# A change to a kernel

A Trainium2 kernel in raw Bass. Each change is traced through the code before it is run; then its result is given, and at the end why.

## The inputs

From the reference program:

~~~python
D_MODEL = 1024
BATCH = 1
SEQ = 512
DEPTH = 2
GRID_W = 64
N_MEM = 256
HEAD_DIM = 64
N_BRANCH = 4
BRANCH_WIDTH = D_MODEL // N_BRANCH
IN_WIDTH = 9 * BRANCH_WIDTH
RET_HEADS = BRANCH_WIDTH // HEAD_DIM
RET_CHUNK = 128
ROPE_THETA = 10000.0
POOL_WINDOWS = (2, 4, 8, 16)
POOL_GROUPS = len(POOL_WINDOWS)
POOL_GROUP_DIM = BRANCH_WIDTH // POOL_GROUPS
NA_HEADS = BRANCH_WIDTH // HEAD_DIM
NA_WIN_ROWS = 8
NA_WIN_COLS = 16
NA_QBLOCK_COLS = 16
NA_KBLOCK_COLS = 2 * NA_QBLOCK_COLS
MEM_HEADS = BRANCH_WIDTH // HEAD_DIM
FF_HIDDEN = -(-8 * D_MODEL // (3 * 256)) * 256
NEG_INF = -1e30
EPS = 1e-6
MEM_LEN = 256
NORM_EPS = 1e-6
BLOCK = 128
SWA_HEADS = 8
SWA_KV_HEADS = 2
SWA_WINDOW = 128
MLA_HEADS = 8
MLA_Q_RANK = 384
MLA_KV_RANK = 256
MLA_NOPE_DIM = 64
MLA_ROPE_DIM = 32
MLA_V_DIM = 64
A_Q = SWA_HEADS * HEAD_DIM
A_KV = SWA_KV_HEADS * HEAD_DIM
EVEN_IN = A_Q + 2 * A_KV + MLA_Q_RANK + MLA_KV_RANK + MLA_ROPE_DIM
DIL_HEADS = D_MODEL // HEAD_DIM
X_HEADS = 4
def setup_inputs(seed=0):
    out = dict(first_inputs(seed))
    for name, value in second_inputs(seed + 1).items():
        if name != "x":
            out[name + "_2"] = value
    return out
def setup_inputs(seed=0):
    import zlib
    import numpy as np
    out = dict(_drawn_inputs(seed))
    spreads = {}
    factors = {'norm_mem_g': 8.0,
     'ret_norm_g': 6.57,
     'pool_scale': 4.115,
     'na_q_norm_g': 8.0,
     'na_k_norm_g': 8.0,
     'na_rpb': 8.0,
     'mem_q_norm_g': 8.0,
     'mem_k_norm_g': 8.0,
     'norm_ffn_g': 2.91,
     'l0_mix_norm_2': 8.0,
     'l0_sinks_2': 64.0,
     'l0_q_norm_2': 8.0,
     'l0_kv_norm_2': 8.0,
     'l0_x_norm_2': 8.0,
     'l0_mem_norm_2': 8.0,
     'l0_ffn_norm_2': 8.0,
     'l1_mix_norm_2': 8.0,
     'l1_x_norm_2': 8.0,
     'l1_mem_norm_2': 8.0,
     'l1_ffn_norm_2': 25.116,
     'final_norm_2': 7.848}
    for name, (base, spread) in spreads.items():
        noise = np.random.default_rng([zlib.crc32(name.encode()), seed]).standard_normal(out[name].shape)
        drawn = base * np.exp(spread * noise) if base else spread * noise
        out[name] = __import__('jax').numpy.asarray(drawn.astype(out[name].dtype))
    for name, factor in factors.items():
        out[name] = (out[name] * factor).astype(out[name].dtype)
    return out
~~~

## The kernel

This version passes the check below. Parts that the changes do not touch are left out, as marked.

~~~python
from contextlib import ExitStack, contextmanager
import numpy as np
import concourse.bass as bass
from concourse import mybir
F32 = mybir.dt.float32
F32R = mybir.dt.float32r
I32 = mybir.dt.int32
ACT = mybir.ActivationFunctionType
ALU = mybir.AluOpType
AX_X = mybir.AxisListType.X
P = 128
D = 1024
S = 512
MEM = 256
HD = 64
KT = D // P
ST = S // P
MT = MEM // P
# ... lines 19 to 29 left out
RW, RA, RD = 4, 4, 2
# ... lines 31 to 33 left out
    at = 0
# ... lines 35 to 47 left out
def chunk_counts():
    ffn = sum(2 * g + KT for g in GROUPS)
    block1 = 24 + 5 * KT + KT + ffn
    even = 20 + KT + 16 + ffn
# ... lines 52 to 64 stand in the diff
class Counts:
    def __init__(self):
        self.n = {}
# ... lines 68 to 70 left out
    def take(self, name):
        i = self.n.get(name, 0)
        self.n[name] = i + 1
        return i
    def at(self, name, i):
        return i + 1 + CREDIT.get(name, 0) + self.loop.get(SAME.get(name, name), 0)
    def last(self, name):
        return self.at(name, self.n.get(name, 0) - 1)
# ... lines 79 to 83 left out
    def repeat(self, eng, times, per):
        first = dict(self.n)
# ... lines 86 to 100 left out
class Signalled:
    def __init__(self, ins, order):
        self.ins, self.order = ins, order
    def then_inc(self, sem, by):
        self.ins.then_inc(sem, by)
        self.order.last, self.order.item = sem, None
        self.order.count(sem)
    def release(self, pa_done, i):
        self.ins.then_inc(pa_done[i % RA], 1)
        self.order.last, self.order.item = pa_done[i % RA], i
class InOrder:
    def __init__(self, eng, counts, nc):
        self.eng, self.counts, self.last, self.item = eng, counts, None, None
        self.vector, self.scalar = nc.vector, nc.scalar
    def count(self, sem):
        given = self.counts.given
        given[sem.name] = given.get(sem.name, 0) + 1
# ... lines 118 to 120 left out
    def wait(self):
        if self.last and self.item is not None:
            self.eng.wait_ge(self.last, self.counts.bank(self.item)[1])
        elif self.last:
            c, name = self.counts, self.last.name
            self.eng.wait_ge(self.last, c.given[name] + CREDIT.get(name, 0) + c.loop.get(SAME.get(name, name), 0))
# ... lines 127 to 153 left out
class Phase:
    def __init__(self, kind, pairs, out, params=None, layer=0):
        self.kind, self.pairs, self.out, self.params, self.layer = kind, pairs, out, params or {}, layer
# ... lines 157 to 177 left out
        return p if self.kind in ("mem", "cross") else p % 2
    def key_tiles(self, i):
        if self.kind in ("dil", "mla"):
# ... lines 181 to 184 left out
    def values(self, vbuf, p, j, kt):
# ... lines 186 to 197 left out
        return vbuf[:, a:a + HD]
    def prepare(self, p):
        return [(self, p, what) for what in self.pieces()]
    def pieces(self):
        return {"dil": ("Cq", "Rq", "Ck", "Rk", "Cv", "Tv"), "cross": ()}[self.kind]
# ... lines 203 to 218 stand in the diff
        [(na, 1, "Nk"), (RET, 0, "Cq")],
        [(RET, 0, "Rq"), (RET, 0, "Ck")],
        [(RET, 0, "Rk"), (RET, 0, "Cg"), (RET, 0, "X")],
        [(RET, 1, "D")],
        [(RET, 1, "X"), (RET, 1, "Cq")],
        [(RET, 1, "Rq"), (RET, 1, "Ck")],
        [(RET, 1, "Rk"), (na, 1, "Cv")],
# ... lines 226 to 234 left out
def second(swa, mla):
    beside = [
        [(LAT, 4, "L")],
        [(swa, 1, "Cq")],
        [(swa, 1, "Rq"), (LAT, 0, "L"), (LAT, 0, "Vs")],
        [(LAT, 0, "V"), (LAT, 1, "L")],
        [(LAT, 2, "L"), (LAT, 0, "NV")],
        [(swa, 2, "Cq"), (LAT, 0, "Qs")],
        [(swa, 2, "Rq"), (swa, 3, "Cq"), (LAT, 0, "Q")],
# ... lines 244 to 271 stand in the diff
    tiles = [(ph, p, a) for ph in phases for p in range(ph.pairs) for a in range(len(ph.tiles))]
    for s in range(0, len(tiles) + 4, 2):
        if s < len(tiles):
            for what in "SN":
                for one in (s, s + 1):
                    yield (what, *tiles[one])
        for one in beside[s // 2]:
            yield ("piece", *one)
        for what, behind in (("T", 2), ("O", 4)):
# ... lines 281 to 291 left out
def schedule(ph, after=()):
# ... lines 293 to 306 left out
        for what, behind in (("T", 2), ("O", 4)):
# ... lines 308 to 310 left out
def build(nc, dram):
    ctx = ExitStack()
    with ctx:
        def sb(name, shape, dt=F32):
            return ctx.enter_context(nc.sbuf_tensor(name, shape, dt))
        def sem(name):
            return ctx.enter_context(nc.semaphore(name))
# ... lines 318 to 323 left out
        w_hi, w_lo = sb("w_hi", [P, RW, 1024], F32R), sb("w_lo", [P, RW, 1024], F32R)
# ... lines 325 to 336 left out
        vbuf = sb("vbuf", [P, 2048])
        work = sb("work", [P, 8, S])
        sm, pr, pt, sg = work[:, 0:4], work[:, 0:5], work[:, 5:7], work[:, 4:8]
        tabs = sb("tabs", [P, S])
        rope = sb("rope", [P, 4, S])
        mats = sb("mats", [P, 5, P])
        ident, blockones, ones, swap64, swap96 = (mats[:, k] for k in range(5))
        par = sb("par", [P, NCOL])
# ... lines 345 to 350 stand in the diff
        acc = qs[:, 1]
        band, band_keys, band_values = mrg[:, 5, 0:2 * P], mrg[:, 6], mrg[:, 7]
        latent_root = (qbuf[:, 3], vbuf[:, S:2 * S])
        mem_sq = b_all[:, KT + 4:KT + 8].rearrange("p a n -> p (a n)").rearrange("p (k n) -> p k n", n=MEM)
        mem_temps = (kbuf[:, 3, 0:MEM], kbuf[:, 3, MEM:2 * MEM])
        mem2_raw = vbuf[:, :].rearrange("p (k n) -> p k n", n=MEM)
        mem2_hl = tuple(m_hi[:, 4 * k:4 * k + 4].rearrange("p a n -> p (a n)").rearrange("p (k n) -> p k n", n=MEM)
# ... lines 358 to 361 left out
        early_values = mrg[:, 2:4].rearrange("p a n -> p (a n)")
        mem2_flat = mrg[:, 4:8].rearrange("p a n -> p (a n)")
        rooted_turns = sq
        rm_early, early_temps = mrg[:, 5, MEM:2 * MEM], (mrg[:, 4, 0:MEM], mrg[:, 4, MEM:2 * MEM])
# ... lines 366 to 368 left out
        turned = work[:, 7]
# ... lines 370 to 380 left out
        pa = [ctx.enter_context(nc.psum_tensor(f"pa{i}", [P, S], F32)) for i in range(RA)]
# ... lines 382 to 385 left out
        turn = sem("pool_turn")
        wsplit = sem("wsplit")
        cdone = sem("cdone")
# ... lines 389 to 393 left out
        pa_full = sem("pa_full")
        pa_done = [sem(f"pa_done{b}") for b in range(RA)]
# ... lines 396 to 417 left out
        rm_full = sem("rm_full")
# ... lines 419 to 432 left out
        def wait_read(eng, n, i):
            b, count = n.bank(i)
            eng.wait_ge(pa_done[b], count)
# ... lines 436 to 438 left out
        def _(sp):
            sp.dma_start(par[:], dram["par"]).then_inc(const_in, 16)
            def load(at, row):
                if at >= RR:
                    sp.wait_ge(wsplit, at - RR + 1)
                sp.dma_start(raw[:, at % RR], dram["w"][row]).then_inc(loaded[at % RR], 16)
            def load_halves(at, row, half):
# ... lines 446 to 451 stand in the diff
                    first += 1
                if last % RR:
                    straight(first, last - 1, ahead)
                    return load(last - 1, last - 1 + ahead)
                with sp.Fori(first // RR, last // RR) as i:
                    for j in range(RR):
                        sp.wait_ge(wsplit, (i - 1) * RR + j + 1)
                        sp.dma_start(raw[:, j], dram["w"][bass.ds(i * RR + j + ahead, 1)].rearrange("a p n -> (a p) n"))\
                          .then_inc(loaded[j], 16)
            load(0, FRONT[0])
            for k in range(KT):
                if k == KT // 2:
                    load(1, FRONT[1])
                sp.dma_start(x[:, k], dram["x"][:, k]).then_inc(x_in[k], 16)
            sp.dma_start(mraw, dram["mem"]).then_inc(aux_in[6], 16)
            sp.dma_start(mats[:], dram["mats"]).then_inc(mats_in, 16)
            n_front = len(FRONT)
            missing = 24 + 5 * KT - n_front
            for l in range(2):
# ... lines 471 to 487 stand in the diff
                pool.wait_ge(loaded[j % RR], (i * (RW // RR) + j // RR + 1) * 16)
                if not first:
                    pool.wait_ge(cdone, (i - 1) * RW + j + 1)
                pool.sem_inc(turn, 1)
                for at in (0, 512):
                    half = slice(at, at + 512)
                    ins = nc.gpsimd.tensor_scalar(w_hi[:, j, half], raw[:, j % RR, half], 1.0, 1.0, ALU.mult, ALU.mult)
# ... lines 495 to 511 left out
        def _(pe):
            n = Counts()
            mm = nc.tensor.matmul
            def next_chunk():
                c = n.take("cdone")
                if c:
                    pe.wait_ge(wsplit, n.at("wsplit", c))
                return c % RW
# ... lines 520 to 522 left out
            def bank_a():
                i = n.take("pa_done")
                wait_read(pe, n, i - RA)
                return pa[i % RA]
# ... lines 527 to 530 left out
            def products(out, weights, acts, first=True, last=True, hold=None, waits=None):
                k_n = len(weights)
                for k in range(k_n):
                    if waits:
                        waits(k)
# ... lines 536 to 545 left out
            H = (h_hi, h_lo)
            B = (b_hi, b_lo)
            MN = (mn_hi, mn_lo)
            EARLY = (mne_hi, mne_lo)
            def act_tile(src, k, cols=slice(None)):
                return src[0][:, k, cols], src[1][:, k, cols]
            def linear(bank, src=H, k_n=KT, k_0=0, width=S, slot=None, w_0=0, hold=None, waits=None):
                s = next_chunk() if slot is None else slot
                split, n.late_split = n.late_split, None
                inside, n.inside = n.inside, []
# ... lines 556 to 562 stand in the diff
                    if starts:
                        wait_first_chunk(k)
                    if split:
                        pe.wait_ge(split_full, split - (k_n - 1 - k))
                    elif own:
                        own(k)
                ins = products(bank[:, 0:width], [w_tile(s, w_0 + k) for k in range(k_n)],
                               [act_tile(src, k_0 + k) for k in range(k_n)], hold=hold, waits=waits)
                assert not inside
                if split and not starts:
# ... lines 573 to 578 stand in the diff
                    i = n.take("sq_used")
                    pe.wait_ge(sq_full, n.at("sq_full", i))
                    mm(bank[:, 0:width], mat, sq[:, i % 2, 0:width], start=(k == 0), stop=(k == k_n - 1))\
# ... lines 582 to 587 left out
            def stream_norm(final=False):
# ... lines 589 to 593 left out
                def sum_up():
# ... lines 595 to 597 left out
                    mm(bank[:, :], ones, pair2[:, last % 2], start=False, stop=True).then_inc(acc_used, 1)
# ... lines 599 to 602 left out
            def rot(mat):
# ... lines 604 to 606 left out
                n.take("pd_full")
                mm(bank[:, :], mat, qs[:, i], start=True, stop=True).then_inc(pd_full, 1)
                return n.take("qk_full")
# ... lines 610 to 616 stand in the diff
                n.qs_item[n.qs_n % 2] = n.n["pa_done"] - 1
                n.qs_n += 1
            def piece(ph, p, what):
                if what in ("Cq", "Ck"):
                    linear(bank_a()).then_inc(cdone, 1)
                    if ph.kind == "cross":
# ... lines 623 to 642 stand in the diff
                    linear(bank_a()).then_inc(cdone, 1)
                elif what == "Cv":
                    linear(bank_a()).then_inc(cdone, 1)
# ... lines 646 to 665 stand in the diff
                elif what == "Rr":
                    n.inside.append(lambda: rot(swap96))
                elif what in ("Qs", "Vs"):
                    pass
                elif what in ("Q", "V"):
                    k_n = 3 if what == "Q" else 2
                    bank = bank_a()
# ... lines 673 to 676 left out
                    ins.then_inc(pa_full, 1)
# ... lines 678 to 684 left out
                elif what == "U":
# ... lines 686 to 690 left out
                    for i in (2 * p, 2 * p + 1):
# ... lines 692 to 697 left out
                        if i < ST - 1:
                            n.take("pa_full")
                            ins.then_inc(pa_full, 1)
# ... lines 701 to 722 left out
                elif what == "Tv":
                    wait_read(pe, n, n.vt_item)
                    for first, last in ((0, 4), (4, 7)) if ph.kind == "na" else ((0, 4),):
                        bank = bank_a()
                        wide = HD if ph.kind == "na" else P
# ... lines 728 to 731 left out
                        ins.then_inc(pa_full, 1)
                elif what in ("Cg", "L"):
                    linear(bank_a()).then_inc(cdone, 1)
                elif what == "Cm":
                    s = next_chunk()
                    if p == 0:
                        pe.wait_ge(split_full, n.latents["NQ"])
                    for j in range(2):
# ... lines 740 to 742 left out
                        ins.then_inc(pa_full, 1)
                    linear(bank_a(), B, 2, 6, slot=s, w_0=6).then_inc(cdone, 1)
# ... lines 745 to 752 left out
            def run(steps):
                base, two = {}, []
                for what, ph, p, a in steps:
# ... lines 756 to 760 left out
                    if what == "S":
                        if a == 0:
                            if (ph.kind, p) in n.ready:
                                pe.wait_ge(qk_full, n.at("qk_full", n.ready.pop((ph.kind, p))))
# ... lines 765 to 767 left out
                            if ph.kind == "cross" and p == 0:
                                for item in n.cross_items:
                                    wait_read(pe, n, item)
# ... lines 771 to 780 left out
                    elif what == "T":
# ... lines 782 to 788 left out
                        ins.then_inc(pa_full, 1)
                    elif what == "O":
# ... lines 791 to 794 left out
                        wait_read(pe, n, base[ph.kind, p, a])
# ... lines 796 to 813 left out
            def retention():
                item = {}
                for i in range(2 * ST + 1):
                    if i < 2 * ST:
                        p, kt = divmod(i, ST)
                        if kt == 0:
                            pe.wait_ge(qk_full, n.at("qk_full", n.ready.pop(("ret", p))))
# ... lines 821 to 829 left out
                    if i >= 1:
# ... lines 831 to 833 left out
                        pe.wait_ge(pd_done, n.at("pd_done", item[i - 1, 1]))
# ... lines 835 to 857 left out
            def residual(src, k_n=KT, prepare=False, each=False):
# ... lines 859 to 864 left out
                with n.repeat(pe, 2, per):
                    for m in range(4):
                        waits = (lambda k: pe.wait_ge(split_full, split - KT + 1 + k)) if each and m == 0 else None
                        linear(bank_d(), src, k_n, hold=lambda: pe.wait_ge(split_full, split), waits=waits)\
# ... lines 869 to 871 left out
            def ffn(last=False, memory2_next=False):
                stream_norm()
                for number, g in enumerate(GROUPS):
                    def up():
                        linear(bank_a()).then_inc(cdone, 1)
                        n.take("late")
                        linear(bank_d()).then_inc(cdone, 1)
# ... lines 879 to 889 left out
                    if ends and memory2_next:
# ... lines 891 to 893 left out
                        mm(bank[:, 0:MEM], ones, mem2_flat[:, 0:MEM], start=True, stop=True).then_inc(pa_full, 1)
# ... lines 895 to 920 left out
            def memory(ph):
                steps = memory_steps(ph.pairs) if ph.layer else early_memory_steps()
                if ph.layer:
# ... lines 924 to 930 stand in the diff
                        piece(ph, m, what)
                        continue
# ... lines 933 to 948 stand in the diff
            pe.wait_ge(set_up, 1)
            for _ in range(12):
                mm(pd[0][:, 0:P], par[:, 0:P], par[:, 0:P], start=True, stop=True)
            def first_memory_root():
                bank = bank_a()
                pe.wait_ge(mem_sq_full, KT)
                for k in range(KT):
                    ins = mm(bank[:, 0:MEM], ones, mem_sq[:, k], start=(k == 0), stop=(k == KT - 1))
                n.take("pa_full")
                ins.then_inc(pa_full, 1)
            for k in range(KT):
                prepared()
            for l in range(2):
                stream_norm()
# ... lines 963 to 969 stand in the diff
                    if l == 0 and k == 3:
                        first_memory_root()
                    piece(*one)
                assert n.n.get("pd_done", 0) % RD == 0
                run(front(mem, na))
# ... lines 975 to 979 left out
            linear(bank_a()).then_inc(cdone, 1)
            note_qs()
            swa, mla = Phase("swa", 4, 0), Phase("mla", 4, 4)
# ... lines 983 to 1017 left out
        def _(act):
# ... lines 1019 to 1024 left out
            def full_a(by_chunk, sums=False):
                i = n.take("pa_done")
                if by_chunk:
                    act.wait_ge(cdone, n.last("cdone"))
                elif sums:
                    for _ in range(sums):
                        k = n.take("summed")
                    act.wait_ge(sq_used, n.at("sq_used", k))
                else:
                    act.wait_ge(pa_full, n.at("pa_full", n.take("pa_full")))
                return i
            def take_a(out, fn=ACT.Copy, by_chunk=True, view=None, **kw):
                if by_chunk:
                    n.take("cdone")
                i = full_a(by_chunk)
                src = pa[i % RA][:, :] if view is None else view(pa[i % RA])
                f(out, src, fn, **kw).release(pa_done, i)
                return i
            def square(src, width=S):
                i = n.take("sq_used")
                act.wait_ge(sq_used, n.free("sq_used", i, 2))
                f(sq[:, i % 2, 0:width], src, ACT.Square).then_inc(sq_full, 1)
            def root(out, size, width=S, k_n=1):
# ... lines 1048 to 1051 left out
                f(out, out, ACT.Exp, scale=-0.5).then_inc(rs_full, 1)
            def hi(dst, src, scale=1.0):
                n.take("split_full")
                f(dst, src, ACT.Copy, scale=scale).then_inc(hi_full, 1)
# ... lines 1056 to 1059 left out
            def exact_root(out, i, width=S, kept=mean, size=D):
# ... lines 1061 to 1065 left out
                f(out, out, ACT.Exp, scale=-0.5).then_inc(rs_full, 1)
            def root_and_square(r, r2, mean_square, scale, **kw):
# ... lines 1068 to 1070 left out
                return f(r2, r, ACT.Square, scale=1.0 if not kw else (0.5 * scale) ** 0.5).then_inc(rs_full, 1)
# ... lines 1072 to 1099 left out
            def head_root(user, width=S):
# ... lines 1101 to 1103 left out
                g = n.take("root")
                i = full_a(False, 1)
                root_and_square(pair2[:, g % 2, 0:width], head_mean[g % 2][:, 0:width], pa[i % RA][:, 0:width], 1.0 / HD,
                                bias=epst[:, 0:1])
# ... lines 1108 to 1113 stand in the diff
                    if ph.kind == "cross":
                        not_here()
                    elif ph.kind in ("na", "mem"):
                        n.take("qk_full")
                        wait_read(act, n, not_here())
                        square(qbuf[:, ph.q_slot(p, 0)] if what == "Cq" else kbuf[:, ph.k_slot(p, 0)])
                    else:
                        to_qs(scale)
                elif what == "Km":
                    n.take("qk_full")
# ... lines 1124 to 1133 stand in the diff
                    act.wait_ge(root_kept, 16)
                    act.wait_ge(dt_part, n.at("dt_part", n.take("dt")))
                    chain(f(lg[:, 1, :], lg[:, 0, :], ACT.Exp, scale=-1.0))
# ... lines 1137 to 1141 left out
                elif what in ("Cv", "Cp"):
                    not_here()
                elif what == "Cg":
                    n.silu.append(not_here())
                elif what in ("Nq", "Nk"):
                    head_root(n.take("turned"), MEM if (ph.kind, what) == ("mem", "Nk") else S)
                elif what == "Md":
                    for k, h in enumerate((h_hi, h_lo)):
# ... lines 1150 to 1160 stand in the diff
                    take_a(vbuf[:, (p % 2) * 512:(p % 2) * 512 + 512], by_chunk=False)
                elif what == "Tv":
                    at = (p % 2) * 1024
                    take_a(vbuf[:, at:at + 512], by_chunk=False)
                    take_a(vbuf[:, at + 512:at + 896], by_chunk=False, view=lambda b: b[:, 0:384])
                elif what == "L":
                    n.latents[p] = not_here()
# ... lines 1168 to 1196 left out
                elif what == "Cm":
# ... lines 1198 to 1202 left out
                    f(kbuf[0:HD, ph.k_slot(p, 0)], bank[0:HD, :], ACT.Copy).then_inc(kcopy, 1)
# ... lines 1204 to 1213 left out
            def run(steps):
                banks = 0
                for what, ph, p, a in steps:
# ... lines 1217 to 1227 left out
                    if what == "S":
# ... lines 1229 to 1235 left out
                        ins = f(pr[:, g % 5, 0:kn * P], src, ACT.Exp, bias=nm[:, g % 4:g % 4 + 1],
                                scale=1.0 if bare else -1.0, accum_out=ls[:, g % 4:g % 4 + 1])
# ... lines 1238 to 1348 left out
                for k in tiles:
                    hi(mn_hi[:, k], mraw[:, k], col(name, k))
            def memory(ph, name):
# ... lines 1352 to 1364 stand in the diff
                act.dma_start(dst, src).then_inc(s, 16)
            def load_mem(name, to=mraw):
                n.take("mem_in")
                load(to, dram[name], aux_in[6])
# ... lines 1369 to 1379 left out
            for l in range(2):
# ... lines 1381 to 1383 left out
                    for k in range(KT):
                        f(mem_sq[:, k], mraw[:, k], ACT.Square).then_inc(mem_sq_full, 1)
                    act.wait_ge(mem_sq_full, KT)
# ... lines 1387 to 1393 stand in the diff
                if l == 0:
                    act.wait_ge(rm_full, 1)
                    load(kept_root, rm_a, root_kept)
                run(front(mem, na))
                load(count, dram["count"], aux_in[3])
                load(poolw, dram["poolw"][l], aux_in[1])
# ... lines 1400 to 1410 left out
                def sines(number):
# ... lines 1412 to 1415 left out
                    if number == 1:
                        act.wait_ge(aux_in[6], 16 * n.n["mem_in"])
                        for k in range(KT):
                            f(mem2_hl[0][:, k], mem2_raw[:, k], ACT.Copy, scale=col("b0_mem", k)).then_inc(mem2_hi, 1)
                        for at in (0, 1024):
                            f(mem2_flat[:, at:at + 1024], vbuf[:, at:at + 1024], ACT.Square).then_inc(mem2_sq, 1)
# ... lines 1422 to 1433 left out
            swa, mla = Phase("swa", 4, 0), Phase("mla", 4, 4)
# ... lines 1435 to 1446 left out
            def cross_and_ffn(l):
                cross = Phase("cross", 4, 4, layer=l)
# ... lines 1449 to 1465 left out
        def _(dve):
# ... lines 1467 to 1478 left out
            def to_t(make, width=S):
                g = n.take("t_full")
                make(t[:, g % 2, 0:width]).then_inc(t_full, 1)
# ... lines 1482 to 1510 left out
            def of_memory(dst, rm):
                n.take("cdone")
                dve.wait_ge(cdone, n.last("cdone"))
                i = n.take("pa_done")
                v.tensor_tensor(dst, pa[i % RA][:, 0:MEM], rm, ALU.mult).release(pa_done, i)
# ... lines 1516 to 1540 left out
            def late_a(dst):
# ... lines 1542 to 1544 left out
                v.tensor_tensor(dst, pa[i % RA][:, :], rx[:, :], ALU.mult).then_inc(late, 1)
            def rooted(dst, grouped=False, scale=None):
# ... lines 1547 to 1549 left out
                src, root = pa[i % RA][:, :], rx[:, :]
                if grouped:
                    src, root = by_column_group(src), by_column_group(root)
# ... lines 1553 to 1575 left out
            def note_a(k=1, is_qs=False):
                for _ in range(k):
                    n.take("pa_done")
                if is_qs:
                    n.qs_item[n.qs_n % 2] = n.n["pa_done"] - 1
                    n.qs_n += 1
            def head_normed(out, gain, width=S):
# ... lines 1583 to 1587 left out
                v.scalar_tensor_tensor(out, rope[:, 3, 0:width], 1.5, out, ALU.subtract, ALU.mult).then_inc(qk_full, 1)
# ... lines 1589 to 1591 left out
            def piece(ph, p, what):
                if what in ("Cq", "Ck"):
                    if ph.kind in ("na", "mem"):
                        rooted(qbuf[:, ph.q_slot(p, 0)] if what == "Cq" else kbuf[:, ph.k_slot(p, 0)],
                               ph.kind == "na")
                    elif ph.kind == "cross":
                        rooted(qbuf[:, p], scale=float(P) ** -0.5)
                    else:
                        n.take("cdone")
                        note_a(1, True)
                elif what == "Cv":
# ... lines 1603 to 1611 stand in the diff
                elif what == "G":
                    l = n.take("rates")
                    dec = par[:, COLS[f"a{l}_decf"]:COLS[f"a{l}_decf"] + 8]
# ... lines 1615 to 1629 left out
                elif what == "Rq":
                    if ph.kind == "mla":
                        roped(qbuf[0:96, ph.q_slot(p, 0)], slice(0, 96), 2, with_root=False).then_inc(qk_full, 1)
# ... lines 1633 to 1636 left out
                elif what == "Rq2":
                    roped(qbuf[0:96, ph.q_slot(p, 1)], slice(0, 96), 2, with_root=False).then_inc(qk_full, 1)
# ... lines 1639 to 1643 left out
                elif what == "Nk":
                    wide = MEM if ph.kind == "mem" else S
                    head_normed(kbuf[:, ph.k_slot(p, 0), 0:wide], ph.params["k"], wide)
                elif what in ("Md", "Rc"):
                    pass
                elif what == "Mk":
# ... lines 1650 to 1659 stand in the diff
                    n.take("cdone")
                    note_a(1, True)
                elif what == "Rr":
                    roped(kbuf[HD:96, 0], slice(HD, 96), 2).then_inc(qk_full, 1)
                elif what in ("Qs", "Vs"):
                    pass
                elif what in ("Q", "V"):
                    note_a()
                elif what in ("NQ", "NV"):
# ... lines 1669 to 1676 left out
                    for k in tiles:
                        gain = col("b0_qn", k) if k < 3 else col("b0_kvn", k - 3)
                        one = k + up, to_t(lambda o: scaled(o, crope[:, k], gain, r)), out
# ... lines 1680 to 1710 left out
            def run(steps):
                gs = {}
                for what, ph, p, a in steps:
# ... lines 1714 to 1740 left out
                    elif what == "N":
                        g = gs[ph.kind, p, a]
                        one = slice(g % 4, g % 4 + 1)
# ... lines 1744 to 1770 left out
            def retention(l):
                first = n.n["pv_done"]
                dve.wait_ge(pv_done, n.at("pv_done", first - 1))
                for i in range(2 * ST + 1):
                    if i < 2 * ST:
# ... lines 1776 to 1779 left out
                        if i >= 2:
                            dve.wait_ge(pv_done, n.at("pv_done", first + 2 * (i - 2) + 1))
# ... lines 1782 to 1815 left out
            def pool_steps(l):
# ... lines 1817 to 1822 left out
                for m in range(2):
# ... lines 1824 to 1826 left out
                    base = lambda rows, a, b: flat(m, a, b, rows)
# ... lines 1828 to 1878 left out
            def ffn(next_name, between=None, beside=None):
                stream_norm()
                for number, g in enumerate(GROUPS):
                    def up(j):
# ... lines 1883 to 1894 left out
                        else:
                            one = bass.ds(j, 1)
# ... lines 1897 to 1940 left out
            def memory(ph, name):
                if ph.layer:
                    memory_norm(name)
                stream_norm()
# ... lines 1945 to 1954 stand in the diff
            chain(v.memset(epst[:, 1:2], 1.0))
            dve.wait_ge(const_in, 16)
            for b in range(RA):
# ... lines 1958 to 2013 left out
            for l in range(2):
# ... lines 2015 to 2018 left out
                if l:
                    dve.wait_ge(root_back, 16)
# ... lines 2021 to 2027 stand in the diff
                    piece(*one)
                run(front(mem, na))
# ... lines 2030 to 2046 left out
            swa, mla = Phase("swa", 4, 0), Phase("mla", 4, 4)
# ... lines 2048 to 2050 left out
            roped(band_keys, slice(0, P), 0, with_root=False, turns=rooted_turns).then_inc(qk_full, 1)
# ... lines 2052 to 2064 left out
            def cross_and_ffn(l):
                cross = Phase("cross", 4, 4, layer=l)
# ... lines 2067 to 2091 left out
    out, at = [], 0
# ... lines 2093 to 2101 left out
def _stream(a):
# ... lines 2103 to 2118 left out
    def cross(l):
# ... lines 2120 to 2154 left out
def _params(a):
# ... lines 2156 to 2175 left out
    row = np.arange(P)
# ... lines 2177 to 2209 left out
def _na_bias(rpb):
# ... lines 2211 to 2214 left out
    for b in range(4):
# ... lines 2216 to 2219 left out
        row = kr[None] - qr[:, None] + 7
# ... lines 2221 to 2245 left out
~~~

## The check

Each version is built for the chip and then run in the instruction-level simulator with its race detector on. The run must end, and the outputs must be finite and agree with the reference within bounds. A version can fail by a data race, a semaphore race, a deadlock, NaN or inf, wrong values, a read of memory that it has not written, or a refusal by the build. The simulator fills memory that was never written with NaN and refuses most reads of bytes that still belong to an earlier tile.

## Change 1, to the kernel above

~~~diff
--- before.py
+++ after.py
@@ -52,13 +52,13 @@
     odd = 24 + KT + 16 + ffn
     return block1, even, odd
 NCHUNK = 2 * chunk_counts()[0] + chunk_counts()[1] + chunk_counts()[2]
-FRONT = [0, 1, 7, 4, 2, 3, 5, 8, 6, 9, 10, 12, 13, 15, 16, 17, 11, 19, 14, 18, 20, 21, 24, 25, 26, 27]
+FRONT = [0, 1, 7, 4, (2, 0), (2, 1), 5, 8, 6, 9, 10, 12, 13, 15, 16, 17, 11, 19, 14, 18, 20, 21, 24, 25, 26, 27]
 for _m in range(1, KT):
     FRONT += [24 + 5 * _m + b for b in range(4)] + [23 + 5 * _m]
 FRONT.append(23 + 5 * KT)
 LAYER = chunk_counts()[0]
-SECOND = [0, 2, 1, 9, 10, 3, 6, 7, 8, 4, 5, 11, 12, 36, 32, 13, 37, 33, 14, 34, (20, 0), 15, 35, (22, 0), 16, 38,
-          (24, 0), 39, (26, 0), (20, 1), (22, 1), (24, 1), (26, 1), 28, 29, 30, 31]
+SECOND = [0, 2, 1, 9, 10, 3, 6, 7, 8, 4, 5, 11, 12, 36, 37, 13, (32, 0), (32, 1), 38, 14, (34, 0), (34, 1),
+          (20, 0), 15, 39, (22, 0), 16, (24, 0), (26, 0), (20, 1), (22, 1), (24, 1), (26, 1), 28, 29, 30, 31]
 NLOADED = NCHUNK - 2 * (24 + 5 * KT - len(FRONT)) - 3
 CREDIT = {"pd_done": RD, "sq_used": 2, "acc_part": 2, "qk_full": 2, "e_full": 0, "pv_done": 2}
 SAME = {"wsplit": "cdone", "sx_full": "acc_part", "hi_full": "split_full", "sq_full": "sq_used", "mrg_full": "mrg"}
@@ -203,16 +203,17 @@
 RET, LAT = Phase("ret", 2, 0), Phase("latents", 1, 0)
 CROSS = Phase("cross", 4, 4)
 def memory_steps(tiles):
-    return [("Cq", 0), ("Cq", 1), ("Cq", 2), ("Cq", 3), ("V", 0), ("V", 1), ("VT", 0), ("V", 2), ("VT", 1), ("V", 3),
-            ("VT", 2), ("K", 0), ("VT", 3), ("K", 1), ("K", 2), ("K", 3)]
+    return [("Cq", 0), ("Cq", 1), ("Cq", 2), ("Cq", 3), ("V", 0), ("V", 1), ("V", 2), ("V", 3),
+            ("K", 0), ("K", 1), ("K", 2), ("K", 3)]
 def early_memory_steps():
     return [("Cq", m) for m in range(4)]
-def before_front(mem, na):
+def before_front(mem, na, l):
+    turn = [(mem, 0, "Tr")] if l == 0 else []
     return [(mem, 0, "Cq"), (mem, 1, "Cq"), (na, 0, "Cq"), (mem, 0, "Nq"), (mem, 1, "Nq"), (na, 0, "Nq"),
-            (mem, 0, "Km"), (mem, 0, "Vm"), (mem, 1, "Vm"), (mem, 0, "Tm"), (mem, 0, "Nk"), (mem, 1, "Km")]
+            (mem, 0, "Km"), (mem, 0, "Vm"), (mem, 1, "Vm"), *turn, (mem, 0, "Nk"), (mem, 1, "Km")]
 def front(mem, na):
     beside = [
-        [(mem, 0, "Dl"), (mem, 1, "Tm"), (na, 0, "Ck"), (mem, 1, "Nk")],
+        [(mem, 0, "Dl"), (na, 0, "Ck"), (mem, 1, "Nk")],
         [(na, 0, "Cv"), (na, 0, "Nk")],
         [(na, 1, "Cq"), (na, 0, "Tv"), (RET, 0, "G")],
         [(na, 1, "Nq"), (na, 1, "Ck"), (RET, 0, "D")],
@@ -244,28 +245,27 @@
         [(LAT, 0, "Kr")],
         [(swa, 3, "Rq"), (LAT, 0, "U"), (CROSS, 0, "Md"), (LAT, 0, "NQ")],
         [(LAT, 1, "U"), (LAT, 1, "NQ")],
-        [(CROSS, 0, "Kx"), (LAT, 2, "NQ")],
-        [(LAT, 0, "Rr"), (CROSS, 0, "Vx"), (LAT, 3, "NQ")],
+        [(CROSS, 0, "Kx"), (LAT, 2, "NQ"), (CROSS, 0, "Tr")],
+        [(LAT, 0, "Rr"), (CROSS, 1, "Kx"), (LAT, 3, "NQ")],
         [(mla, 0, "Cm")],
-        [(mla, 0, "Rq"), (mla, 0, "Rq2"), (CROSS, 1, "Kx"), (LAT, 0, "Rc")],
-        [(CROSS, 1, "Vx"), (CROSS, 0, "Tx")],
-        [(mla, 1, "Cm"), (CROSS, 1, "Tx")],
+        [(mla, 0, "Rq"), (mla, 0, "Rq2"), (CROSS, 0, "Vx"), (CROSS, 1, "Vx"), (LAT, 0, "Rc")],
+        [(CROSS, 2, "Kx")],
+        [(mla, 1, "Cm")],
         [],
-        [(mla, 1, "Rq"), (mla, 1, "Rq2"), (CROSS, 2, "Vx")],
-        [(LAT, 0, "A"), (CROSS, 2, "Tx")],
+        [(mla, 1, "Rq"), (mla, 1, "Rq2"), (CROSS, 2, "Vx"), (CROSS, 3, "Vx")],
+        [(LAT, 0, "A")],
         [(LAT, 1, "A")],
         [(mla, 2, "Cm")],
-        [(mla, 2, "Rq"), (mla, 2, "Rq2"), (CROSS, 3, "Vx")],
-        [(LAT, 2, "A"), (CROSS, 3, "Tx")],
+        [(mla, 2, "Rq"), (mla, 2, "Rq2"), (CROSS, 3, "Kx")],
+        [(LAT, 2, "A")],
         [(LAT, 3, "A")],
         [(mla, 3, "Cm")],
-        [(mla, 3, "Rq"), (mla, 3, "Rq2"), (CROSS, 2, "Kx")],
-        [(LAT, 4, "A")],
+        [(mla, 3, "Rq"), (mla, 3, "Rq2"), (LAT, 4, "A")],
         [(LAT, 5, "A")],
-        [(CROSS, 3, "Kx"), (CROSS, 0, "Mk")],
-        [(LAT, 6, "A")],
+        [],
+        [(LAT, 6, "A"), (CROSS, 0, "Mk")],
         [(LAT, 7, "A")],
-        [], [], [],
+        [], [], [], [],
     ]
     return one_run((swa, mla), beside)
 def one_run(phases, beside):
@@ -345,6 +345,7 @@
         epst = sb("epst", [P, 2])
         nm, ls, rl, es = (sb(n, [P, 4]) for n in ("nm", "ls", "rl", "es"))
         lg = sb("lg", [P, 5, 8])
+        rm_cols = sb("rm_cols", [P, 2, MT])
         sgain = sb("sgain", [P, 4])
         rm_a, rm_x = vbuf[:, 2048 - MEM:2048], rope[:, 2, 0:MEM]
         nsink = sb("nsink", [P, 8])
@@ -446,6 +447,11 @@
                 sp.wait_ge(wsplit, at - RR + 1)
                 part = dram["w"][row:row + 2, :, 512 * half:512 * half + 512].rearrange("a p n -> p a n")
                 sp.dma_start(raw[:, at % RR].rearrange("p (a n) -> p a n", a=2), part).then_inc(loaded[at % RR], 16)
+            def load_any(at, base, row):
+                if isinstance(row, int):
+                    load(at, base + row)
+                else:
+                    load_halves(at, base + row[0], row[1])
             def straight(first, last, ahead):
                 if first % RR:
                     load(first, first + ahead)
@@ -471,17 +477,19 @@
                 begin = l * (LAYER - missing)
                 for k, row in enumerate(FRONT):
                     if l or k >= RR:
-                        load(begin + k, l * LAYER + row)
+                        load_any(begin + k, l * LAYER, row)
                     if l == 0 and k == RR:
                         sp.dma_start(rope[:, 0:2], dram["rope1"]).then_inc(rope_in, 16)
                 straight(begin + n_front, (l + 1) * (LAYER - missing), (l + 1) * missing)
             begin = 2 * (LAYER - missing)
             for k, row in enumerate(SECOND):
-                if isinstance(row, int):
-                    load(begin + k, 2 * LAYER + row)
-                else:
-                    load_halves(begin + k, 2 * LAYER + row[0], row[1])
-            straight(begin + len(SECOND), NLOADED, 2 * missing + 3)
+                load_any(begin + k, 2 * LAYER, row)
+            ahead = 2 * missing + 3
+            values = NCHUNK - (chunk_counts()[2] - 24 - KT) + 4
+            straight(begin + len(SECOND), values - ahead, ahead)
+            for c in range(4):
+                load_halves(values - ahead + c, values + 2 * (c // 2), c % 2)
+            straight(values - ahead + 4, NLOADED, ahead)
         @block.gpsimd
         def _(pool):
             def split(i, j, first):
@@ -556,7 +564,7 @@
                 starts = n.n["cdone"] == 1
                 own = waits
                 def waits(k):
-                    if inside and k in (3, 5):
+                    if inside and k in ((3, 5) if k_n == KT else (1, 3)):
                         turn = inside.pop(0)
                         if turn:
                             turn()
@@ -573,6 +581,30 @@
                     n.sum_up()
                 return ins
             n.late_split, n.inside = None, []
+            def values_of_memory(c, memory, waits=None):
+                s = next_chunk()
+                if c % 2 == 0:
+                    n.value_bank = bank_a()
+                inside, n.inside = n.inside, []
+                for k in range(KT // 2):
+                    for i in range(MT):
+                        at = slice(P * i, P * i + P)
+                        mh, ml = (m[:, KT // 2 * (c % 2) + k, at] for m in memory)
+                        for e, (a, b) in enumerate(((mh, w_hi), (mh, w_lo), (ml, w_hi))):
+                            weights = b[:, s].rearrange("p (a k n) -> p k a n", a=2, n=P)[:, k]
+                            ins = mm(n.value_bank[:, 2 * P * i:2 * P * i + 2 * P], a, weights,
+                                     start=(c % 2 == 0 and k == 0 and i == 0 and e == 0),
+                                     stop=(c % 2 == 1 and k == KT // 2 - 1 and i == MT - 1 and e == 2))
+                    if inside and k in (1, 2):
+                        inside.pop(0)()
+                assert not inside
+                ins.then_inc(cdone, 1)
+            def turn_root(root):
+                bank = bank_a()
+                n.take("pa_full")
+                for i in range(MT):
+                    ins = nc.tensor.transpose(bank[:, P * i:P * i + P], root[:, P * i:P * i + P], ident)
+                ins.then_inc(pa_full, 1)
             def square_sum(k_n, mat, width=S, bank=None):
                 bank = bank or bank_a()
                 for k in range(k_n):
@@ -610,7 +642,6 @@
             n.qs_item = [0, 0]
             n.qs_n = 0
             n.ready = {}
-            n.vm_item = {}
             n.cross_items = []
             n.latents = {}
             def note_qs():
@@ -623,20 +654,17 @@
                         n.cross_items = n.cross_items[-7:] + [n.n["pa_done"] - 1]
                     elif ph.kind not in ("na", "mem"):
                         note_qs()
-                elif what in ("Km", "Vm"):
+                elif what == "Km":
                     bank = bank_a()
-                    if (what, p) == ("Km", 0):
+                    if p == 0:
                         pe.wait_ge(split_full, n.last("split_full"))
                     linear(bank, MN, width=MEM).then_inc(cdone, 1)
-                    n.vm_item[p] = n.n["pa_done"] - 1 if what == "Vm" else n.vm_item.get(p)
-                elif what == "Tm":
-                    bank = bank_a()
-                    n.take("pa_full")
-                    wait_read(pe, n, n.vm_item[p])
-                    for i in range(MT):
-                        ins = nc.tensor.transpose(bank[:, P * i:P * i + P],
-                                                  turned[:, MEM * p + P * i:MEM * p + P * i + P], ident)
-                    ins.then_inc(pa_full, 1)
+                elif what == "Vm":
+                    values_of_memory(p, MN)
+                elif what == "Tr":
+                    if ph.kind == "mem":
+                        pe.wait_ge(rm_full, 1)
+                    turn_root(rm_a if ph.kind == "mem" else rm_early)
                 elif what in ("D", "X", "Dl", "G"):
                     pass
                 elif what in ("Cp", "Z"):
@@ -646,20 +674,13 @@
                     n.vt_item = n.n["pa_done"] - 1
                 elif what in ("Md", "Mk", "Rc"):
                     pass
-                elif what in ("Kx", "Vx"):
+                elif what == "Kx":
                     bank = bank_a()
-                    if (what, p) == ("Kx", 0):
+                    if p == 0:
                         pe.wait_ge(mem2_back, 32)
                     linear(bank, EARLY, width=MEM).then_inc(cdone, 1)
-                    n.vm_item[p] = n.n["pa_done"] - 1 if what == "Vx" else n.vm_item.get(p)
-                elif what == "Tx":
-                    bank = bank_a()
-                    n.take("pa_full")
-                    wait_read(pe, n, n.vm_item[p])
-                    at = MEM * (p % 2)
-                    for i in range(MT):
-                        ins = nc.tensor.transpose(bank[:, P * i:P * i + P], turned[:, at + P * i:at + P * i + P], ident)
-                    ins.then_inc(pa_full, 1)
+                elif what == "Vx":
+                    values_of_memory(p, EARLY)
                 elif what == "Kr":
                     linear(bank_a()).then_inc(cdone, 1)
                     note_qs()
@@ -924,7 +945,6 @@
                     for m in range(KT):
                         n.take("split_full")
                 split = n.last("split_full")
-                item = {}
                 n.cross_items.clear()
                 for what, m in steps:
                     if what == "Cq":
@@ -933,16 +953,7 @@
                     if (what, m) == ("V", 0):
                         pe.wait_ge(split_full, split)
                     if what == "V":
-                        linear(bank_a(), MN, width=MEM).then_inc(cdone, 1)
-                        item[m] = n.n["pa_done"] - 1
-                    elif what == "VT":
-                        bank = bank_a()
-                        n.take("pa_full")
-                        wait_read(pe, n, item[m])
-                        for i in range(MT):
-                            ins = nc.tensor.transpose(bank[:, P * i:P * i + P], work[:, 4 + m % 2, P * i:P * i + P],
-                                                      ident)
-                        ins.then_inc(pa_full, 1)
+                        values_of_memory(m, MN)
                     else:
                         linear(bank_a(), MN, width=MEM).then_inc(cdone, 1)
                         n.cross_items = n.cross_items[-7:] + [n.n["pa_done"] - 1]
@@ -963,7 +974,7 @@
                 for m in range(KT):
                     n.take("split_full")
                 mem, na = Phase("mem", 2, 6), Phase("na", 2, 4)
-                for k, one in enumerate(before_front(mem, na)):
+                for k, one in enumerate(before_front(mem, na, l)):
                     if l == 0 and k == 2:
                         pe.wait_ge(mats_in, 16)
                         n.sum_up()
@@ -1108,6 +1119,16 @@
             def not_here():
                 n.take("cdone")
                 return n.take("pa_done")
+            def values_of_memory(c, out, wide, which, first=0):
+                n.take("cdone")
+                if c % 2 == 0:
+                    return
+                i = full_a(True)
+                for k in range(MT):
+                    at = first + wide * k + P * (c - 1)
+                    ins = f(out[:, at:at + 2 * P], pa[i % RA][:, 2 * P * k:2 * P * k + 2 * P], ACT.Copy,
+                            scale=rm_cols[:, which, k:k + 1])
+                ins.release(pa_done, i)
             def piece(ph, p, what):
                 if what in ("Cq", "Ck"):
                     scale = {"dil": 0.125, "swa": 0.125}.get(ph.kind, 1.0) if what == "Cq" else 1.0
@@ -1124,10 +1145,10 @@
                     wait_read(act, n, not_here())
                     square(kbuf[:, p, 0:MEM], MEM)
                 elif what == "Vm":
-                    not_here()
-                elif what == "Tm":
-                    take_a(vbuf[:, 1024:1024 + MT * 256].rearrange("p (i c) -> p i c", i=MT)[:, :, p * P:p * P + P],
-                           by_chunk=False, view=lambda b: b[:, 0:MT * P].rearrange("p (i c) -> p i c", i=MT))
+                    values_of_memory(p, vbuf, 2 * P, 0, first=1024)
+                elif what == "Tr":
+                    take_a(rm_cols[:, int(ph.kind == "cross")], by_chunk=False,
+                           view=lambda b: b[:, 0:MT * P].rearrange("p (i c) -> p c i", i=MT)[:, 0])
                 elif what == "Dl":
                     load(distance, dram["delta"], aux_in[2])
                 elif what == "G":
@@ -1150,11 +1171,10 @@
                         load(h[:, 0:4].bitcast(F32), kept_mem2[k], mem2_back)
                 elif what == "Mk":
                     pass
-                elif what in ("Kx", "Vx"):
+                elif what == "Kx":
                     not_here()
-                elif what == "Tx":
-                    take_a(early_values.rearrange("p (i c) -> p i c", i=MT)[:, :, p * P:p * P + P],
-                           by_chunk=False, view=lambda b: b[:, 0:MT * P].rearrange("p (i c) -> p i c", i=MT))
+                elif what == "Vx":
+                    values_of_memory(p, early_values, 4 * P, 1)
                 elif what == "Tv" and ph.kind == "swa":
                     take_a(band_values, by_chunk=False)
                 elif what == "Tv" and ph.kind != "na":
@@ -1352,13 +1372,11 @@
                 if ph.layer:
                     memory_norm(name)
                 stream_norm()
-                wide = ph.pairs * P
                 for what, m in memory_steps(ph.pairs) if ph.layer else early_memory_steps():
                     if what == "Cq":
                         piece(ph, m, what)
-                    elif what == "VT":
-                        take_a(vbuf[:, 0:MT * wide].rearrange("p (i c) -> p i c", i=MT)[:, :, m * P:m * P + P],
-                               by_chunk=False, view=lambda b: b[:, 0:MT * P].rearrange("p (i c) -> p i c", i=MT))
+                    elif what == "V":
+                        values_of_memory(m, vbuf, 4 * P, 1)
                     else:
                         not_here()
             def load(dst, src, s):
@@ -1387,7 +1405,7 @@
                 act.wait_ge(split_full, n.last("split_full"))
                 load(nabias[:], dram["nabias"][l], aux_in[0])
                 mem, na = Phase("mem", 2, 6), Phase("na", 2, 4)
-                for k, one in enumerate(before_front(mem, na)):
+                for k, one in enumerate(before_front(mem, na, l)):
                     if l == 0 and k == 3:
                         exact_root(rm_a, full_a(False), MEM, kept=mem_temps[0])
                     piece(*one)
@@ -1603,9 +1621,10 @@
                     rooted(turned, ph.kind == "na")
                 elif what == "Km":
                     of_memory(kbuf[:, p, 0:MEM], rm_a)
-                elif what == "Vm":
-                    of_memory(turned[:, MEM * p:MEM * p + MEM], rm_a)
-                elif what == "Tm":
+                elif what in ("Vm", "Vx"):
+                    n.take("cdone")
+                    note_a(p % 2)
+                elif what == "Tr":
                     note_a()
                 elif what in ("Dl", "X"):
                     pass
@@ -1650,10 +1669,6 @@
                     chain(v.tensor_copy(rm_x, rm_early))
                 elif what == "Kx":
                     of_memory(early_keys[:, p], rm_early)
-                elif what == "Vx":
-                    of_memory(turned[:, MEM * (p % 2):MEM * (p % 2) + MEM], rm_early)
-                elif what == "Tx":
-                    note_a()
                 elif what == "L":
                     rooted(crope[:, p])
                 elif what == "Kr":
@@ -1945,10 +1960,9 @@
                 for what, m in memory_steps(ph.pairs) if ph.layer else early_memory_steps():
                     if what == "Cq":
                         piece(ph, m, what)
-                    elif what == "VT":
-                        note_a()
                     elif what == "V":
-                        of_memory(work[:, 4 + m % 2, 0:MEM], rm_x)
+                        n.take("cdone")
+                        note_a(m % 2)
                     else:
                         of_memory(kbuf[:, m, 0:MEM], rm_x)
             chain(v.memset(epst[:, 0:1], EPS))
@@ -2021,7 +2035,7 @@
                 mem = Phase("mem", 2, 6, {"q": sgain[:, 2 * l + 1:2 * l + 2], "k": col(f"a{l}_mk")})
                 na = Phase("na", 2, 4, {"q": sgain[:, 2 * l:2 * l + 1], "k": col(f"a{l}_nak")}, l)
                 n.pool, n.pool_item = pool_steps(l), []
-                for k, one in enumerate(before_front(mem, na)):
+                for k, one in enumerate(before_front(mem, na, l)):
                     if l == 0 and k == 3:
                         note_a()
                         exact_root(rm_a, MEM, kept=mem_temps[0], step=mem_temps[1], end=rm_full)
~~~

### Trace

1. Hunks in order.
- FRONT and SECOND: chunks 2 and 3 become `(2, 0), (2, 1)`; the second-block chunks are reordered, with halves of pairs 32 and 34.
- Step lists: "VT", "Tm" and "Tx" go. "Tr" is added, at l == 0 only in `before_front`, and once for CROSS.
- `beside` of the second block is reordered around Kx and Vx.
- New SBUF `rm_cols` [P, 2, MT], fp32, 16 bytes per partition.
- `load_any` on SP, and four half loads for the last memory's values.
- `linear`: the inside turns sit at (1, 3) when k_n is not KT.
- PE `values_of_memory` (one PSUM bank over two chunks) and `turn_root`; `n.vm_item` goes.
- PE pieces Vm, Tr, Kx, Vx, and `memory`.
- ACT `values_of_memory`, which scales by `rm_cols`; pieces Vm, Tr, Vx; `memory`.
- DVE: Vm, Vx, V and Tr only count; the `of_memory` writes of values are gone.

2. Chunk order in FRONT. The pieces are mem Cq 0, mem Cq 1, na Cq, Km 0, Vm 0, Vm 1, and later Km 1. FRONT begins 0, 1, 7, 4, (2,0), (2,1), and 5 follows. In `load_halves`, `row:row + 2` with half 0 fetches columns 0..511 of rows 2 and 3, laid out as (a n). So chunk position 4 holds k tiles 0..3 for both output groups, and position 5 holds k tiles 4..7. PE reads `m[:, KT // 2 * (c % 2) + k, at]`: c=0 uses tiles 0..3, c=1 tiles 4..7. These agree.

3. The weight view. `"p (a k n) -> p k a n"` with a=2, n=128 gives k=4; `[:, k]` is [P, 2, 128] with a step of 512, 256 moving elements. The output slice is 256 fp32 wide. For i=0 and 1 the columns are 0..255 and 256..511, exactly one 2 KiB bank. Steps later than dim 0 stay inside the partition, so the operand is legal for PE.

4. Are the PSUM flags right with two regions in one bank? `start` is true only at c=0, k=0, i=0, e=0. The Trainium skill's PSUM page says the first flagged matmul clears the bits of the whole bank, so i=1's first product finds clear bits and overwrites. Later products add. At c=1 nothing starts again, and the bank is the kept `n.value_bank`. The sum is correct.

5. Counter agreement for Vm. PE takes a bank at c=0 only, and cdone at both chunks. ACT takes cdone at both and pa_done at c=1 through `full_a(True)`. DVE takes cdone and runs `note_a(p % 2)`: 0, then 1. Vm 0 and Vm 1 are adjacent in the list, so no other bank item slips between them. One release per bank: `ins.release(pa_done, i)` after k=1. The counts match and no hang arises here.

6. Now the scale operand. ACT at c=1 does `f(out[:, at:at + 2 * P], ..., ACT.Copy, scale=rm_cols[:, which, k:k + 1])` with which=0, k=0 then 1. Who writes `rm_cols[:, 0]` before this? The only printed writer is the ACT piece "Tr": `take_a(rm_cols[:, int(ph.kind == "cross")], ...)`. ACT walks `for k, one in enumerate(before_front(mem, na, l))` and calls `piece(*one)` in list order. At l=0 the list is:
 k=0 mem 0 Cq; 1 mem 1 Cq; 2 na 0 Cq; 3 mem 0 Nq; 4 mem 1 Nq; 5 na 0 Nq; 6 mem 0 Km; 7 mem 0 Vm; 8 mem 1 Vm; 9 mem 0 Tr; 10 mem 0 Nk; 11 mem 1 Km.
 At k=7, c=0, so ACT returns after counting cdone. At k=8, c=1, so ACT waits for cdone and then issues both scaled copies, reading `rm_cols[:, 0, 0:1]` and `rm_cols[:, 0, 1:2]`. At k=9 it first writes those eight bytes. The read comes before the write in ACT's own stream.

7. Could the copy be postponed past Tr? The call is made straight in `piece` (`values_of_memory(p, vbuf, 2 * P, 0, first=1024)`), with no deferred closure like those in `n.inside`. The skill's PSUM page calls ScalarE's queue strict FIFO, so the engine cannot swap them. PE likewise runs `turn_root(rm_a ...)` only after both value chunks, so the transposed root does not yet exist in any bank.

8. Could another line fill `rm_cols`? It is a fresh `sb("rm_cols", [P, 2, MT])`, not an alias, and the whole diff names it only in the declaration, this scale and the Tr destination. The unchanged code cannot name a buffer that the change introduces. The two `epst` memsets shown touch other memory. So on the first layer the four-byte scales are bytes never written, NaN in the simulator, on every schedule.

9. Is Tr itself sound? PE waits `rm_full` 1 before reading `rm_a`, and `turn_root` puts tokens on partitions in columns 0..127 and 128..255. The view `"p (i c) -> p c i"` at `[:, 0]` takes columns 0 and 128, giving [P, 2], matching `rm_cols[:, 0]`. pa_full is taken and raised once. The contents would be right, only late. At l=1 there is no Tr and the layer-0 value persists, so that layer would be served.

10. The cross side. CROSS Tr stands beside Kx 0, well before Vx 1, so `rm_cols[:, 1]` is written before it is read; the last `memory` reads index 1 later still. SECOND's 36, 37, 13, (32,0), (32,1), 38, 14, (34,0), (34,1), (20,0), 15, 39, (22,0), 16 follows Kx0, Kx1, Cm0, Vx0, Vx1, Kx2, Cm1, Vx2, Vx3, A, Cm2, Kx3, A, Cm3. PE's read of `rm_early` has no wait of its own in the printed lines; Kx 0 before it waits `mem2_back` 32, and the ordering of that root rests on left-out lines.

11. Inside turns. `values_of_memory` pops at k=1 and 2 and calls without testing for None. Whether None is ever queued there lies in left-out lines, and that place comes long after step 6.

12. Weighing. The build has nothing printed to refuse, and the first two chunks of values run cleanly. The certain fault met first is ACT's read of `rm_cols[:, 0]` at Vm 1 of layer 0, one step ahead of Tr, its only writer. The forecast is an uninitialised read; if it were not caught at the read, the same bytes would put NaN into `vbuf`.

Verdict before the run: it reads memory that it has not written, or goes out of bounds (chance of passing: 3 in 100).

### Result

The version read memory that it had not written, or went out of bounds.

~~~text
RuntimeError: Attempt to read data for sbuf tensor rm_cols (id: 36) accessed memory that's uninitialized
~~~

## Trying a fix

Steps 6 to 8 already found this fault. The message's rm_cols (id: 36) is the scale that Vm 1 reads through `rm_cols[:, which, k:k + 1]` at l == 0, one piece ahead of Tr. While ACT counts the values' bank at the second half, Tr has to precede Vm 0: between the two halves, its ACT `pa_done` number would be the values' bank.

~~~diff
--- before.py
+++ after.py
@@ -211,5 +211,5 @@
     turn = [(mem, 0, "Tr")] if l == 0 else []
     return [(mem, 0, "Cq"), (mem, 1, "Cq"), (na, 0, "Cq"), (mem, 0, "Nq"), (mem, 1, "Nq"), (na, 0, "Nq"),
-            (mem, 0, "Km"), (mem, 0, "Vm"), (mem, 1, "Vm"), *turn, (mem, 0, "Nk"), (mem, 1, "Km")]
+            (mem, 0, "Km"), *turn, (mem, 0, "Vm"), (mem, 1, "Vm"), (mem, 0, "Nk"), (mem, 1, "Km")]
 def front(mem, na):
     beside = [
~~~

All three engines walk this list, so Tr fills both columns before the scaled copies and the bank numbers stay aligned. Tr takes no weight chunk, and the hooks at k == 2 and k == 3 keep their places. PE waits for `rm_full` earlier, but its producer at k == 3 does not depend on Vm. The remaining risk is a hidden fault: an untested None among the inside turns, the cross root's ordering, or ACT's wait between Tr and the scale read. Chance of passing: 77 in 100.

The patched version passed the check.

The run confirms that the order Km 0, Tr, Vm 0, Vm 1 passes; the patched version was not run on a chip. The patch cures the fault and keeps the whole change.

## Why change 1 failed

The rule comes from the check: no read before the first write. That the ScalarE queue cannot swap the two pieces comes from the Trainium skill's PSUM page, which calls it strict FIFO. Before the change, VectorE scaled these values with `of_memory(..., rm_a)`, after its own `exact_root` at k == 3 had filled `rm_a`. A chip would be harmed too, by the code's own order: leftover SBUF bytes would scale layer 0's memory values (not run).

The trace in hindsight. The forecast was right. Step 6 decided it by walking the twelve-entry list, and steps 7 and 8 closed the ways out, a deferred copy and a second writer.

Step 11 and the ordering of `rm_early` in step 10 rested on left-out lines, and the failing run stopped too early to settle either. ACT's wait between `Tr` and the scale read, which the try names as a risk, rests on left-out lines too. The patched version passed the check with those lines unchanged, which settles them for the simulator only. Step 5 holds as long as no piece that takes a bank stands between `Vm` 0 and `Vm` 1; the patched version keeps the two adjacent.

To carry over. When a per-column factor moves from an elementwise multiply into a scale operand held in a new buffer, walk the consuming engine's list and check that the piece writing the buffer comes before the first piece that reads it. If the writer is then moved among pieces that share a PSUM bank, check that every engine still numbers the banks in PE's order.
